# A change to a kernel

A Trainium2 kernel in Tile for eight cores. Each change is traced through the code before it is run; then its result is given, and at the end why.

## The inputs

From the reference program:

~~~python
D_MODEL = 1024
BATCH = 1
SEQ = 512
DEPTH = 1
HEAD_DIM = 64
ATTN_SCALE = HEAD_DIM ** -0.5
QBLK = 128
A_HEADS = 8
A_LATENT = 128
IDX_HEADS = 8
IDX_DIM = 64
IDX_SCALE = (IDX_HEADS * IDX_DIM) ** -0.5
TOPK_MAX = 256
B_HEADS = 4
C_GROUPS = ((128, 1), (512, 4), (2048, 16))
C_HEADS_PER_GROUP = 4
C_HEADS = C_HEADS_PER_GROUP * len(C_GROUPS)
N_BUCKETS = 32
MAX_DISTANCE = 2048
N_BIAS_HEADS = A_HEADS + B_HEADS + C_HEADS
D_FF = -(-8 * D_MODEL // (3 * 256)) * 256
N_BRANCH = 3
IN_SPLITS = (A_HEADS * HEAD_DIM, A_LATENT, IDX_HEADS * IDX_DIM, IDX_DIM, IDX_HEADS,
             B_HEADS * 2 * HEAD_DIM, B_HEADS * 2 * HEAD_DIM, B_HEADS * 2 * HEAD_DIM,
             C_HEADS * HEAD_DIM, C_HEADS * HEAD_DIM, C_HEADS * HEAD_DIM,
             D_MODEL, D_MODEL, D_MODEL)
IN_WIDTH = sum(IN_SPLITS)
EPS = 1e-6
kernel_name = 'hybrid_dsa_diff_dilated_gated_block'
_drawn_inputs = setup_float32
def setup_float32(seed: int = 0) -> dict:
    key = jax.random.key(0)
    ks = jax.random.split(key, 24)
    f32 = jnp.float32
    nrm = lambda k, shape, s: jax.random.normal(k, shape, f32) * s
    gain = lambda k, shape: 1.0 + 0.02 * jax.random.normal(k, shape, f32)
    L, D = DEPTH, D_MODEL
    return {
        'x': nrm(ks[0], (BATCH, SEQ, D), 1.0),
        'c': nrm(ks[1], (BATCH, D), 1.0),
        'w_ada': nrm(ks[2], (L, D, 6 * D), D ** -0.5),
        'b_ada': nrm(ks[3], (L, 6 * D), 0.02),
        'g_norm1': gain(ks[4], (L, D)),
        'w_in': nrm(ks[5], (L, D, IN_WIDTH), D ** -0.5),
        'w_uk': nrm(ks[6], (L, A_HEADS, HEAD_DIM, A_LATENT), HEAD_DIM ** -0.5),
        'w_uv': nrm(ks[7], (L, A_HEADS, A_LATENT, HEAD_DIM), A_LATENT ** -0.5),
        'g_kv': gain(ks[8], (L, A_LATENT)),
        'lam_q1': nrm(ks[9], (L, HEAD_DIM), 0.1),
        'lam_k1': nrm(ks[10], (L, HEAD_DIM), 0.1),
        'lam_q2': nrm(ks[11], (L, HEAD_DIM), 0.1),
        'lam_k2': nrm(ks[12], (L, HEAD_DIM), 0.1),
        'g_subln': gain(ks[13], (L, 2 * HEAD_DIM)),
        'w_branch_a': nrm(ks[14], (L, A_HEADS * HEAD_DIM, D), (A_HEADS * HEAD_DIM) ** -0.5),
        'w_branch_b': nrm(ks[15], (L, B_HEADS * 2 * HEAD_DIM, D), (B_HEADS * 2 * HEAD_DIM) ** -0.5),
        'w_branch_c': nrm(ks[16], (L, C_HEADS_PER_GROUP * HEAD_DIM, D), (C_HEADS_PER_GROUP * HEAD_DIM) ** -0.5),
        'w_out': nrm(ks[17], (L, D, D), D ** -0.5),
        'g_norm2': gain(ks[18], (L, D)),
        'w_gate_up': nrm(ks[19], (L, D, 2 * D_FF), D ** -0.5),
        'w_down': nrm(ks[20], (L, D_FF, D), D_FF ** -0.5),
        'rel_bias': nrm(ks[21], (N_BUCKETS, N_BIAS_HEADS), 0.5),
        'g_final': gain(ks[22], (D,)),
    }
def setup_float32(seed=0):
    import zlib
    import numpy as np
    out = dict(_drawn_inputs(seed))
    spreads = {}
    factors = {'g_norm1': 4.097,
     'g_kv': 8.0,
     'lam_q1': 22.987,
     'lam_k1': 34.566,
     'lam_k2': 40.128,
     'g_subln': 28.778,
     'g_norm2': 4.641,
     'g_final': 8.138,
     'lam_q2': 8.0}
    for name, (base, spread) in spreads.items():
        noise = np.random.default_rng([zlib.crc32(name.encode()), seed]).standard_normal(out[name].shape)
        drawn = base * np.exp(spread * noise) if base else spread * noise
        out[name] = __import__('jax').numpy.asarray(drawn.astype(out[name].dtype))
    for name, factor in factors.items():
        out[name] = (out[name] * factor).astype(out[name].dtype)
    return out
def setup_inputs():
    return {k: jnp.asarray(v).astype(jnp.bfloat16) for k, v in setup_float32(0).items()}
~~~

## The kernel

This version passes the check below.

~~~python
import math
import numpy as np
import ml_dtypes
from concourse import mybir
import concourse.bass as bass
F32, BF, FH = mybir.dt.float32, mybir.dt.bfloat16, mybir.dt.float16
ACTF = mybir.ActivationFunctionType
ALU = mybir.AluOpType
RG = [list(range(8))]
NEG = -30000.0
EPS = 1e-6
def input_shard_spec():
    return {}
def _bucket(d):
    n = np.maximum(d, 0)
    nf = np.maximum(n, 1).astype(np.float32)
    lg = 16 + (np.log(nf / np.float32(16)) / np.float32(math.log(128)) * 16).astype(np.int32)
    return np.where(n < 16, n, np.minimum(lg, 31))
def _tables():
    oh = np.zeros((8, 33, 2560), np.float32)
    sm = np.zeros((8, 128, 256), np.float32)
    for r in range(8):
        y = np.arange(1024)
        d = 511 + r - y
        cols = []
        cols.append((d, d >= 0))
        cols.append((d, (d >= 0) & (d <= 128)))
        for g in range(2):
            dd = 4 * (126 + r // 4 - np.arange(256))
            ok = (dd >= 0) if g == 0 else (dd >= 0) & (dd % 16 == 0)
            cols.append((dd, ok))
        d = np.concatenate([c[0] for c in cols])
        ok = np.concatenate([c[1] for c in cols])
        b = np.where(ok, _bucket(d), 32)
        oh[r, b, np.arange(2560)] = 1.0
        p = np.arange(128)
        tq = 8 * (p % 64) + r
        f = (p // 64)[:, None] * 256 + np.arange(256)[None]
        sm[r] = np.where(f <= tq[:, None], -f * 1e-30, -1e30)
    cst = np.zeros((128, 448), np.float32)
    cst[:, :128] = np.eye(128)
    cst[:, 128:192] = np.concatenate([np.eye(64), np.eye(64)])
    for q in range(128):
        cst[63 - q % 64, 192 + q] = 1.0
        cst[16 * (q // 16) + 15 - q % 16, 320 + q] = 1.0
    return oh.astype(ml_dtypes.bfloat16), sm, cst.astype(ml_dtypes.bfloat16)
def kernel(tc, ins, outs):
    nc = tc.nc
    V, A, T, G, S = nc.vector, nc.scalar, nc.tensor, nc.gpsimd, nc.sync
    oh_np, sm_np, cst_np = _tables()
    oh_d = nc.inline_tensor(oh_np.reshape(8 * 33, 2560), name="ohtab")
    sm_d = nc.inline_tensor(sm_np.reshape(8 * 128, 256), name="smtab")
    cst_d = nc.inline_tensor(cst_np, name="csttab")
    LN = nc.dram_tensor("lines_nat", [16, 1024], BF)
    LG = nc.dram_tensor("lines_g", [4, 512], BF)
    with tc.sbuf_pool(name="cst", bufs=1) as cp, tc.sbuf_pool(name="wk", bufs=2) as wk, tc.psum_pool(name="ps", bufs=1) as pp:
        SHARE = dict(rl4="s7", junk="wo", jva="wbr", jvb="wgu", xtt="s1", yo="s1", hT="s3", h2="s3", wa2="s4", yrr="s4", oh="s5", wd="s5",
                     lin="s6", x1="s6", wa1="s7", acts="s7", qa="s8", bqo="s9", mg0="s9", bko="s10", mg1="s10",
                     cqo="s11", mg2="s11", cko="s12", sq2="s12", vud="s13", h2o="s13", ckd="s14",
                     xo="s16", xa="s16", gt2bc="s17", dg2="s19", wg1="s17", x2="s17", w1="s18", xTo="s18", zo="s19", of="s19",
                     vo="s20", sqf="s20", sm="s21", olT="s21")
        def sb(shape, dt, name):
            return cp.tile(shape, dt, name=name, tag=SHARE.get(name, name))
        def ps(name, dt=F32, n=512, tag="mm"):
            return pp.tile([128, n], dt, name=name, tag=tag, bufs={"mm": 4, "pt": 2, "acc": 2}[tag])
        def mm(out, l, r, start=True, stop=True):
            i = T.matmul(out, lhsT=l, rhs=r, start=start, stop=stop, skip_group_check=True)
            if pin[0]:
                tc.keep_in_program_order(i)
        pin = [False]
        heads = {}
        def ch(key, ins):
            if key in heads:
                tc.add_manual_dep(ins.ins, heads[key], mybir.DependencyInfo(mybir.DependencyClass.NoSync, mybir.DependencyReason.DATA), reason="issue order")
            heads[key] = ins.ins.name
            return ins
        def busy(l, r, n):
            w = ps("bz", tag="acc")
            for _ in range(n):
                mm(w[:], l, r)
        _ev = [0]
        def evac(out, in_, scale=None, eng=None):
            _ev[0] ^= 1
            e = eng or (A if _ev[0] else V)
            if e is A:
                if scale is None:
                    A.copy(out, in_)
                else:
                    A.mul(out, in_, scale)
            else:
                if scale is None:
                    V.tensor_copy(out, in_)
                else:
                    V.tensor_scalar_mul(out, in_, scale)
        def tau(t):
            return t[:].rearrange("p (s i) -> p s i", s=8)
        def tau_ps(ap):
            return ap.rearrange("p (i s) -> p s i", s=8)
        n_ag = [0]
        def bcast(pairs):
            outs_ = [p[0] for p in pairs]
            n_ag[0] += 1
            with tc.collective(replica_groups=RG, shared_outs=outs_, sems=len(pairs), stream=n_ag[0]) as cc:
                incs = []
                for k, (o, i, pat, kind) in enumerate(pairs):
                    kw = {"repeat": pat} if kind == "g" else {"rearrange": pat}
                    if "ii" in pat:
                        kw["sizes"] = {"j": 4, "ii": 16}
                    incs.append(cc.remote_dma_broadcast_einops(o, i, remote_sem=cc.sems[k], **kw))
                for k, (o, i, pat, kind) in enumerate(pairs):
                    cc.wait_inc(cc.sems[k], incs[k], acquire=[o])
        def gate(dst, src, eng=None):
            if eng is G:
                G.tensor_copy(dst, src)
            elif eng is A:
                A.copy(dst, src)
            else:
                V.tensor_copy(dst, src)
        def ld(**kw):
            tc.keep_in_program_order(S.dma_start(**kw))
        w_in = ins["w_in"][0].rearrange("(k p) n -> p k n", p=128)
        w_ada = ins["w_ada"][0].rearrange("(k p) n -> p k n", p=128)
        rows = sb([81, 128], BF, "rows")
        ld(out=rows[0:8, :], in_=ins["c"][:, :].rearrange("o (k p) -> (o k) p", p=128))
        cst = sb([128, 448], BF, "cst")
        ld(out=cst[:], in_=cst_d[:, :])
        xtt = sb([128, 4, 1024], BF, "xtt")
        xt = [xtt[:, a, :] for a in range(4)]
        xv = ins["x"][0].rearrange("(i s) d -> s i d", s=8)
        for a in range(4):
            if a == 2:
                pid = nc.partition_id()
                wa1 = sb([128, 8, 256], BF, "wa1")
                ld(out=wa1[:], in_=w_ada[:, :, bass.ds(pid * 256, 256)])
            ld(out=xt[a], in_=ins["x"][0, 128 * a:128 * a + 128, :])
        ld(out=rows[8:56, :], in_=ins["b_ada"][:, :].rearrange("o (k p) -> (o k) p", p=128))
        ld(out=rows[56:64, :], in_=ins["g_norm1"][:, :].rearrange("o (k p) -> (o k) p", p=128))
        ld(out=rows[64:72, :], in_=ins["g_norm2"][:, :].rearrange("o (k p) -> (o k) p", p=128))
        ld(out=rows[72:80, :], in_=ins["g_final"][:].rearrange("(k p) -> k p", p=128))
        ld(out=rows[80:81, :], in_=ins["g_subln"][:, :])
        wg1 = sb([128, 8, 128], BF, "wg1")
        ld(out=wg1[:, :, 0:64], in_=w_in[:, :, bass.ds(pid * 64, 64)])
        ld(out=wg1[:, :, 64:128], in_=w_in[:, :, bass.ds(pid * 64 + 640, 64)])
        sm = sb([128, 256], F32, "sm")
        G.dma_start(out=sm[:], in_=sm_d[bass.ds(pid * 128, 128), :])
        tab = sb([33, 56], BF, "tab")
        V.memset(tab[:], 0.0)
        V.memset(tab[32:33, :], NEG)
        G.dma_start(out=tab[0:32, 0:24], in_=ins["rel_bias"][:, :])
        oh = sb([33, 2560], BF, "oh")
        G.dma_start(out=oh[:], in_=oh_d[bass.ds(pid * 33, 33), :])
        gkv = sb([64, 128], BF, "gkv")
        G.dma_start(out=gkv[:], in_=ins["g_kv"][:, :].broadcast_to([64, 128]))
        lamv = sb([128, 4, 64], BF, "lamv")
        for k, n in enumerate(("lam_q1", "lam_k1", "lam_q2", "lam_k2")):
            G.dma_start(out=lamv[:, k, :], in_=ins[n][:, :].broadcast_to([128, 64]))
        warm = sb([128, 1], F32, "warm")
        V.memset(warm[:], 0.0)
        A.activation(warm[:], warm[:], ACTF.Exp)
        idb = cst[:, 0:128]
        fb = cst[:, 192:320]
        fa = cst[:, 320:448]
        onesb = sb([128, 128], BF, "onesb")
        V.memset(onesb[:], 1.0 / 128)
        onesk = sb([128, 128], BF, "onesk")
        V.memset(onesk[:], 1.0 / 1024)
        idh = sb([128, 192], FH, "idh")
        V.tensor_copy(idh[:], cst[:, 0:192])
        idH = idh[:, 0:128]
        epst = sb([128, 1], F32, "epst")
        V.memset(epst[:], EPS)
        mh = sb([128, 4], F32, "mh")
        V.memset(mh[:], -0.5)
        def rpow(out, in_, eps=None):
            A.activation(out, in_, ACTF.Abs_reciprocal_sqrt, bias=epst[0:out.shape[0], :])
        one1 = sb([128, 1], F32, "one1")
        V.memset(one1[:], 1.0)
        def preload(f, src):
            return A.activation(warm[0:1], src, f, scale=0.0, bias=one1[0:1])
        def mod_mm(w, n, name):
            pm = ps("pm" + name, tag="acc")
            for q in range(n):
                for k in range(8):
                    mm(pm[:, q:q + 1], w[:, k, q * 128:q * 128 + 128], cact[:, k:k + 1], k == 0, k == 7)
            ml = sb([128, n], F32, "ml" + name)
            V.tensor_scalar_mul(ml[:], pm[:, 0:n], 0.5)
            return ml
        def mod_ag(ml, n, name):
            mo = sb([128, 8, n], F32, "mo" + name)
            bcast([(mo[:], ml[:], "R p f -> S p R f", "g")])
            return mo
        pin[0] = True
        with tc.high_priority():
            pvt = ps("pvt", BF, 512, "pt")
            T.transpose(pvt[:, 0:8], rows[0:8, :], idb[0:8, 0:8])
            ct = sb([128, 8], F32, "ct")
            V.tensor_copy(ct[:], pvt[:, 0:8])
            cth = sb([128, 8], F32, "cth")
            A.activation(cth[:], ct[:], ACTF.Tanh, scale=0.5)
            cact = sb([128, 8], FH, "cact")
            V.scalar_tensor_tensor(out=cact[:], in0=cth[:], scalar=1.0, in1=ct[:], op0=ALU.add, op1=ALU.mult)
            ml1 = mod_mm(wa1, 2, "a")
            mo1 = mod_ag(ml1, 2, "a")
        tc.keep_in_program_order(preload(ACTF.Abs_reciprocal_sqrt, cth[0:1, 0:1]))
        busy(onesk[:], wa1[:, 0:2, :].rearrange("p k n -> p (k n)"), 7)
        pvt2 = ps("pvt2", BF, 512, "pt")
        T.transpose(pvt2[:, 0:81], rows[:], idb[0:81, 0:81])
        vt = sb([128, 81], F32, "vt")
        V.tensor_copy(vt[:], pvt2[:, 0:81])
        w1 = sb([128, 8, 200], BF, "w1")
        tc.keep_in_program_order(G.tensor_copy(w1[0:1, 0, 0:1], ml1[0:1, 0:1]))
        gfb = sb([128, 512], BF, "gfb")
        idf = sb([128, 128], F32, "idf")
        tc.keep_in_program_order(G.tensor_copy(idf[:], cst[:, 0:128]))
        pairm = sb([128, 128], F32, "pairm")
        for u in range(2):
            tc.keep_in_program_order(G.tensor_copy(pairm[:, 64 * u:64 * u + 64], cst[:, 128:192]))
        ck1 = sb([96, 8, 128], FH, "ck1")
        tc.keep_in_program_order(G.memset(ck1[64:96], 0.0))
        cqz = sb([96, 3, 8, 64], FH, "cqz")
        tc.keep_in_program_order(G.memset(cqz[:], 0.0))
        reps = sb([128, 2, 4, 128], BF, "reps")
        for half in range(2):
            for j in range(4):
                tc.keep_in_program_order(G.tensor_copy(reps[:, half, j, :].rearrange("p (h i) -> p h i", h=8),
                              idb[:, None, 64 * half + 16 * j:64 * half + 16 * j + 16].broadcast_to([128, 8, 16])))
        ld(out=w1[:, :, 0:128], in_=w_in[:, :, 512:640])
        ld(out=w1[:, :, 128:200], in_=w_in[:, :, 1152:1224])
        wg3 = sb([128, 8, 128], BF, "wg3")
        ld(out=wg3[:, :, 0:64], in_=w_in[:, :, bass.ds(pid * 64 + 1224, 64)])
        ld(out=wg3[:, :, 64:128], in_=w_in[:, :, bass.ds(pid * 64 + 1736, 64)])
        qa = sb([128, 512], FH, "qa")
        wv = sb([128, 8, 160], BF, "wv")
        ld(out=wv[:, :, 0:64], in_=w_in[:, :, bass.ds(pid * 64 + 2248, 64)])
        for q, g in enumerate((0, 1, 2)):
            ld(out=wv[:, :, 64 + 32 * q:96 + 32 * q], in_=w_in[:, :, bass.ds(pid * 32 + 4296 + 256 * g, 32)])
        wuk = sb([64, 8, 128], BF, "wuk")
        ld(out=wuk[:], in_=ins["w_uk"][0].rearrange("h d c -> d h c"))
        wg4 = sb([128, 8, 192], BF, "wg4")
        for t, base in enumerate((2760, 3528)):
            for q, g in enumerate((1, 2, 0)):
                ld(out=wg4[:, :, 96 * t + 32 * q:96 * t + 32 * q + 32],
                            in_=w_in[:, :, bass.ds(pid * 32 + base + 256 * g, 32)])
        wz = sb([128, 8, 3, 128], BF, "wz")
        ld(out=wz[:].rearrange("p k b n -> p k (b n)"), in_=w_in[:, :, bass.ds(pid * 384 + 5064, 384)])
        ss = sb([128, 4], F32, "ss")
        rx = sb([128, 4], F32, "rx")
        junk = sb([128, 1024], FH, "junk")
        jv = [sb([128, 1024], FH, "jva"), sb([128, 1024], FH, "jvb")]
        dgx = sb([128, 4, 128], FH, "dgx")
        for a in range(4):
            if a % 2 == 0:
                tc.keep_in_program_order(A.activation(junk[:], xt[a], ACTF.Square, scale=1.0 / 32, accum_out=ss[:, a:a + 1]))
            else:
                j2 = jv[a // 2]
                V.tensor_tensor_reduce(out=j2[:], in0=xt[a], in1=xt[a], scale=1.0 / 1024, scalar=0.0, op0=ALU.mult, op1=ALU.add, accum_out=ss[:, a:a + 1])
            rpow(rx[:, a:a + 1], ss[:, a:a + 1])
            V.tensor_scalar_mul(dgx[:, a, :], idH, rx[:, a:a + 1])
        mod1 = sb([128, 16], F32, "mod1")
        V.tensor_add(mod1[:], mo1[:].rearrange("p r f -> p (r f)"), vt[:, 8:24])
        a1 = sb([128, 8], F32, "a1")
        V.scalar_tensor_tensor(out=a1[:], in0=mod1[:, 8:16], scalar=1.0, in1=vt[:, 56:64], op0=ALU.add, op1=ALU.mult)
        hT = sb([128, 8, 512], FH, "hT")
        for k in range(8):
            pt = ps("pt", tag=("mm" if k % 2 else ("pt" if k < 4 else "acc")))
            for a in range(4):
                mm(pt[:, a * 128:a * 128 + 128], xt[a][:, k * 128:k * 128 + 128], dgx[:, a, :])
            if k % 2 == 0:
                A.activation(hT[:, k, :], pt[:], ACTF.Identity, bias=mod1[:, k:k + 1], scale=a1[:, k:k + 1])
            else:
                V.tensor_scalar(out=hT[:, k, :], in0=pt[:], scalar1=a1[:, k:k + 1], scalar2=mod1[:, k:k + 1], op0=ALU.mult, op1=ALU.add)
        pg = ps("pg1")
        for k in range(8):
            mm(pg[:], wg1[:, k, :], hT[:, k, :], k == 0, k == 7)
        hTo = sb([128, 8, 64], FH, "hTo")
        V.tensor_copy(hTo[:], hT[:, :, bass.DynSlice(pid, 64, step=8)])
        po = ps("po", tag="acc")
        for k in range(8):
            mm(po[64:128, 200:264], w1[:, k, 128:192], hTo[:, k, :], k == 0, k == 7)
        A.copy(tau(qa)[:, 0:4], tau_ps(pg[:])[:, 0:4])
        V.tensor_copy(tau(qa)[:, 4:8], tau_ps(pg[:])[:, 4:8])
        kxo = sb([128, 64], FH, "kxo")
        V.tensor_copy(kxo[64:128, :], po[64:128, 200:264])
        rq = sb([128, 8, 64], FH, "rq")
        ikx = sb([128, 8, 64], FH, "ikx")
        bcast([(rq[:], qa[:], "R p (S i) -> S p R i", "a"),
               (ikx[64:128], kxo[64:128, :], "R p i -> S p R i", "g")])
        lin = sb([128, 1024], BF, "lin")
        pl = ps("pl")
        for c in range(4):
            mm(pl[32 * c:32 * c + 32, :], tab[:, 0:32], oh[:, c * 512:c * 512 + 512])
        V.tensor_copy(lin[:, 0:512], pl[:])
        pl = ps("pl")
        for g in range(2):
            mm(pl[0:32, 256 * g:256 * g + 256], tab[:, 16 + 4 * g:48 + 4 * g], oh[:, 2048 + 256 * g:2304 + 256 * g])
        V.tensor_copy(lin[0:32, 512:1024], pl[0:32, :])
        pin[0] = False
        for c in range(2):
            ld(out=LN[0:12, 512 * c:512 * c + 512], in_=lin[32 * c:32 * c + 12, 0:512])
        for c in range(2):
            ld(out=LN[12:16, 512 * c:512 * c + 512], in_=lin[76 + 32 * c:80 + 32 * c, 0:512])
        ld(out=LG[:, :], in_=lin[0:4, 512:1024])
        for k in range(8):
            mm(po[0:64, 0:200], hTo[:, k, :], w1[:, k, :], k == 0, k == 7)
        for k in range(8):
            mm(po[64:128, 192:200], hTo[:, k, :], w1[:, k, 192:200], k == 0, k == 7)
        iws = sb([128, 4], F32, "iws")
        pow4 = po[:, 192:200].rearrange("p (a b) -> p a b", b=2)
        for h2 in range(2):
            V.tensor_scalar_mul(iws[64 * h2:64 * h2 + 64, :], pow4[64 * h2:64 * h2 + 64, :, h2], 512 ** -0.5)
        wsel = sb([128, 4, 64], FH, "wsel")
        for p in range(4):
            V.tensor_scalar_mul(wsel[:, p, :], idh[:, 128:192], iws[:, p:p + 1])
        skv = sb([64, 1], F32, "skv")
        rkv = sb([64, 1], F32, "rkv")
        junk2 = sb([64, 128], F32, "junk2")
        A.activation(junk2[:], po[0:64, 0:128], ACTF.Square, scale=128 ** -0.5, accum_out=skv[:])
        rpow(rkv[:], skv[:])
        kvo = sb([64, 128], FH, "kvo")
        V.scalar_tensor_tensor(out=kvo[:], in0=po[0:64, 0:128], scalar=rkv[:], in1=gkv[:], op0=ALU.mult, op1=ALU.mult)
        ptk = ps("ptk", FH, 512, "pt")
        T.transpose(ptk[:, 0:64], kvo[:], idH[0:64, 0:64])
        kvxo = sb([128, 64], FH, "kvxo")
        A.copy(kvxo[:], ptk[:, 0:64])
        kvx = sb([128, 8, 64], FH, "kvx")
        kvn = sb([128, 4, 128], FH, "kvn")
        def nat(ap, n):
            return ap[:, :, 0:n // 8].rearrange("p s i -> p i s")
        lj = sb([128, 64], F32, "lj")
        ls = sb([128, 2], F32, "ls")
        for k in range(2):
            tc.keep_in_program_order(V.tensor_tensor_reduce(out=lj[:], in0=lamv[:, 2 * k, :], in1=lamv[:, 2 * k + 1, :], scale=1.0, scalar=0.0, op0=ALU.mult, op1=ALU.add, accum_out=ls[:, k:k + 1]))
        bBC = sb([128, 8, 512], BF, "bBC")
        gate(bBC[0:1, 0, 0:1], qa[0:1, 0:1], A)
        V.memset(bBC[64:128], 0.0)
        ld(out=bBC[0:64], in_=bass.AP(tensor=LN, offset=1024 * 8 + 7, ap=[[8, 64], [1024, 8], [1, 512]]))
        bG = sb([128, 8, 128], BF, "bG")
        V.memset(bG[64:128], 0.0)
        ld(out=bG[0:64], in_=bass.AP(tensor=LG, offset=0, ap=[[2, 64], [256, 8], [1, 128]]))
        xo = sb([64, 1024], BF, "xo")
        ld(out=xo[:], in_=xv[bass.ds(pid, 1)].rearrange("o i d -> (o i) d"))
        bA = sb([128, 512], BF, "bA")
        for h in range(8):
            ld(out=bA[16 * h:16 * h + 16, :], in_=bass.AP(tensor=LN, offset=1024 * h + 7, ap=[[8, 16], [1, 512]]))
        wuv = sb([128, 8, 64], BF, "wuv")
        ld(out=wuv[:], in_=ins["w_uv"][0].rearrange("h c e -> c h e"))
        pg = ps("pg3")
        for k in range(8):
            mm(pg[:], wg3[:, k, :], hT[:, k, :], k == 0, k == 7)
        bqo = sb([64, 512], FH, "bqo")
        bko = sb([64, 512], FH, "bko")
        pss = ps("pss", tag="acc")
        rl4 = sb([128, 4, 512], FH, "rl4")
        rls = []
        for hp in range(4):
            pi = ps("pi", tag=("mm" if hp % 2 else "pt"))
            for h2 in range(2):
                mm(pi[64 * h2:64 * h2 + 64, :], rq[64:128, 2 * hp + h2, :], nat(ikx[64:128], 512))
            rl = rl4[:, hp, :]
            if hp in (0, 2):
                A.activation(rl, pi[:], ACTF.Relu)
            else:
                V.tensor_scalar_max(rl, pi[:], 0.0)
            rls.append(rl)
        for hp in range(4):
            for half in range(2):
                mm(pss[64 * half:64 * half + 64, 0:256], wsel[:, hp, :], rls[hp][:, half * 256:half * 256 + 256], hp == 0, hp == 3)
        sc = sb([128, 256], F32, "sc")
        V.tensor_add(sc[:], pss[:, 0:256], sm[:])
        top = sb([128, 128], F32, "top")
        scw = [sb([128, 256], F32, f"scw{k}") for k in range(2)]
        cur = sc
        for it in range(16):
            V.max(out=top[:, 8 * it:8 * it + 8], in_=cur[:])
            if it < 15:
                nxt = scw[it % 2]
                V.match_replace(out=nxt[:], in_to_replace=top[:, 8 * it:8 * it + 8], in_values=cur[:], imm_value=-3e38)
                cur = nxt
        topb = sb([64, 128], F32, "topb")
        V.tensor_copy(topb[:], top[64:128, :])
        mrg = sb([64, 128], F32, "mrg")
        V.tensor_max(mrg[:], top[0:64, :], topb[:, ::-1])
        thr = sb([128, 1], F32, "thr")
        V.tensor_reduce(out=thr[0:64, :], in_=mrg[:], axis=mybir.AxisListType.X, op=ALU.min)
        V.tensor_copy(thr[64:128, :], thr[0:64, :])
        mk = sb([128, 256], BF, "mk")
        V.tensor_scalar(out=mk[:], in0=sc[:], scalar1=thr[:], scalar2=NEG, op0=ALU.is_lt, op1=ALU.mult)
        evac(tau(bqo), tau_ps(pg[0:64, :]), 0.125, eng=A)
        evac(bko[:], pg[64:128, :], eng=A)
        pv = ps("pv")
        for j in range(4):
            for k in range(8):
                mm(pv[:, 96 * j:96 * j + 96], hT[:, k, 128 * j:128 * j + 128], wv[:, k, 0:96], k == 0, k == 7)
        vo = sb([128, 4, 64], FH, "vo")
        vco = sb([128, 4, 32], FH, "vco")
        pv3 = pv[:, 0:384].rearrange("p (j e) -> p j e", j=4)
        A.copy(vo[:], pv3[:, :, 0:64])
        A.copy(vco[:], pv3[:, :, 64:96])
        bq = sb([64, 8, 64], FH, "bq")
        kk = sb([96, 8, 512], FH, "kk")
        bk = kk[0:64]
        va = sb([128, 4, 8, 64], FH, "va")
        vc = sb([128, 4, 8, 32], FH, "vc")
        bcast([(bq[:], bqo[:], "R p (S i) -> S p R i", "a"),
               (bk, bko[:], "R p t -> S p R t", "g"),
               (va[:], vo[:], "R p j e -> S p j R e", "g"),
               (vc[:], vco[:], "R p j e -> S p j R e", "g"),
               (kvx[:], kvxo[:], "R p i -> S p R i", "g"),
               (kvn[:], kvo[:], "R (j ii) c -> S (ii R) j c", "g")])
        pgq = ps("pg4q")
        for k in range(8):
            mm(pgq[0:96, :], wg4[:, k, 0:96], hT[:, k, :], k == 0, k == 7)
        cqo = sb([96, 512], FH, "cqo")
        evac(tau(cqo), tau_ps(pgq[0:96, :]), 0.125, eng=A)
        pgk = ps("pg4k")
        for k in range(8):
            mm(pgk[0:96, :], wg4[:, k, 96:192], hT[:, k, :], k == 0, k == 7)
        cko = sb([96, 512], FH, "cko")
        evac(cko[64:96, :], pgk[64:96, :], eng=A)
        ckd = sb([64, 8, 128], FH, "ckd")
        for w in range(2):
            evac(ckd[:, 4 * w:4 * w + 4, :], pgk[0:64, :].rearrange("p (m u) -> p u m", u=4), eng=A)
        pu = ps("pu")
        for u in range(4):
            for k in range(8):
                mm(pu[:, 64 * u:64 * u + 64], hT[:, k, u::4], wv[:, k, 96:160], k == 0, k == 7)
        vud = sb([128, 8, 2, 32], FH, "vud")
        for w in range(2):
            evac(vud[:, 4 * w:4 * w + 4, :].rearrange("p u g e -> p (u g e)"), pu[:, 0:256], eng=A)
        cq = sb([96, 8, 64], FH, "cq")
        vu = sb([128, 2, 8, 32], FH, "vu")
        bcast([(cq[:], cqo[:], "R p (S i) -> S p R i", "a"),
               (kk[64:96], cko[64:96, :], "R p t -> S p R t", "g"),
               (ck1[0:64], ckd[:], "R p S t -> S p R t", "a"),
               (vu[:], vud[:], "R p S g e -> S p g R e", "a")])
        wa2 = sb([128, 8, 512], BF, "wa2")
        tc.keep_in_program_order(G.tensor_copy(wa2[0:1, 0, 0:1], cq[0:1, 0, 0:1]))
        for g in range(3):
            tc.keep_in_program_order(G.tensor_copy(cqz[32 * g:32 * g + 32, g], cq[32 * g:32 * g + 32]))
        ql = sb([128, 4, 8, 16], FH, "ql")
        pq = ps("pq", tag="pt")
        for h in range(8):
            mm(pq[:, 64 * h:64 * h + 64], wuk[:, h, :], rq[0:64, h, :])
        A.mul(ql[:], pq[:].rearrange("c (h j i) -> c j h i", h=8, j=4), 0.125)
        ld(out=wa2[:], in_=w_ada[:, :, bass.ds(pid * 512 + 2048, 512)])
        wba = sb([128, 10, 1024], BF, "wbr")
        ld(out=wba[:, 4:8, :], in_=ins["w_branch_b"][0].rearrange("(k p) n -> p k n", p=128))
        ld(out=wba[:, 8:10, :], in_=ins["w_branch_c"][0].rearrange("(k p) n -> p k n", p=128))
        ld(out=wba[:, 0:4, :], in_=ins["w_branch_a"][0].rearrange("(k p) n -> p k n", p=128))
        wo = sb([128, 8, 1024], BF, "wo")
        w_out = ins["w_out"][0].rearrange("(k p) n -> p k n", p=128)
        wgu = sb([128, 8, 2, 352], BF, "wgu")
        w_gu = ins["w_gate_up"][0].rearrange("(k p) n -> p k n", p=128)
        wd = sb([128, 3, 1024], BF, "wd")
        zo = sb([128, 8, 3, 64], FH, "zo")
        def z_proj(b):
            pz = ps("pz")
            for k in range(8):
                mm(pz[:], wz[:, k, b, :], hT[:, k, :], k == 0, k == 7)
            A.activation(zo[:, :, b, :], tau_ps(pz[:]), ACTF.Tanh, scale=0.5)
        le = sb([128, 2], F32, "le")
        tc.keep_in_program_order(A.activation(le[:], ls[:], ACTF.Exp))
        nlam = sb([128, 1], F32, "nlam")
        V.tensor_sub(nlam[:], le[:, 1:2], le[:, 0:1])
        V.tensor_scalar_add(nlam[:], nlam[:], -(0.8 - 0.6))
        s0 = sb([128, 1], F32, "s0")
        V.scalar_tensor_tensor(out=s0[:], in0=le[:, 0:1], scalar=1.0, in1=le[:, 1:2], op0=ALU.add, op1=ALU.add)
        V.reciprocal(s0[:], s0[:])
        lamw = sb([128, 1], F32, "lamw")
        V.tensor_copy(lamw[0:64], s0[0:64])
        V.tensor_mul(lamw[64:128], nlam[64:128], s0[64:128])
        epsb = sb([128, 1], F32, "epsb")
        V.tensor_scalar(out=epsb[:], in0=s0[:], scalar1=s0[:], scalar2=EPS, op0=ALU.mult, op1=ALU.mult)
        gsl = sb([128, 1], F32, "gsl")
        V.tensor_scalar_mul(gsl[:], vt[:, 80:81], 1.0 - (0.8 - 0.6))
        oT = sb([128, 10, 64], FH, "oT")
        obT = ps("obT", tag="acc")
        olT = sb([128, 8, 4, 16], FH, "olT")
        def soft_a(parts, sep=False):
            n = len(parts)
            mx = wk.tile([128, 2], F32, name="mx", tag="mx", bufs=4)
            for q, (pap, o, w) in enumerate(parts):
                ch("V", V.tensor_reduce(out=mx[:, q:q + 1], in_=pap, axis=mybir.AxisListType.X, op=ALU.max, negate=True))
            if n == 2 and not sep:
                ch("V", V.tensor_tensor(out=mx[:, 0:1], in0=mx[:, 0:1], in1=mx[:, 1:2], op=ALU.min))
            P = wk.tile([128, 768], FH, name="P", tag="P", bufs=3)
            sm_ = wk.tile([128, 2], F32, name="sme", tag="sme", bufs=4)
            for q, (pap, o, w) in enumerate(parts):
                e = q if sep else 0
                ch("A", A.activation(P[:, o:o + w], pap, ACTF.Exp, bias=mx[:, e:e + 1], accum_out=sm_[:, q:q + 1]))
            return P, sm_, n, sep
        def soft_b(P, sm_, k, sep, mult):
            if k == 2 and not sep:
                ch("V", V.tensor_add(sm_[:, 0:1], sm_[:, 0:1], sm_[:, 1:2]))
            rs = wk.tile([128, 2], F32, name="rs", tag="rs", bufs=4)
            n = 2 if sep else 1
            ch("V", V.reciprocal(rs[:, 0:n], sm_[:, 0:n]))
            dgs = []
            for e in range(n):
                dg = wk.tile([128, 128], FH, name="dg", tag="dg", bufs=4)
                if mult is None:
                    ch("V", V.tensor_scalar_mul(dg[:], idH, rs[:, e:e + 1]))
                else:
                    ch("V", V.tensor_scalar(out=dg[:], in0=idH, scalar1=rs[:, 0:1], scalar2=mult, op0=ALU.mult, op1=ALU.mult))
                dgs.append(dg)
            return P, dgs
        def ptr(P, dg, nb):
            PT = wk.tile([128, 6, 128], FH, name="PT", tag="PT", bufs=3)
            for b0 in range(0, nb, 4):
                w = min(4, nb - b0)
                pT = ps("pT", tag="pt")
                for b in range(w):
                    mm(pT[:, b * 128:b * 128 + 128], P[:, (b0 + b) * 128:(b0 + b) * 128 + 128], dg[1 if len(dg) == 2 and b == nb - 1 else 0][:])
                ch("A", A.copy(PT[:, b0:b0 + w, :].rearrange("p a b -> p (a b)"), pT[:, 0:128 * w]))
            return PT
        def b_logits(h):
            pb = ps("pb")
            mm(pb[:], fb[0:64], bBC[0:64, h, :], True, False)
            for m in range(2):
                mm(pb[64 * m:64 * m + 64, :], bq[:, 2 * h + m, :], bk[:, 2 * h + m, :], False, m == 1)
            return [(pb[:], 0, 512)], 512, lamw[:]
        def b_out(h, PT):
            for m in range(2):
                for b in range(4):
                    mm(obT[:, 64 * h:64 * h + 64], va[:, b, 2 * h:2 * h + 2, :].rearrange("p r e -> p (r e)"), PT[:, b, 64 * m:64 * m + 64],
                       m == 0 and b == 0, m == 1 and b == 3)
        def b_norm0():
            sqb = sb([128, 256], BF, "sqb")
            ch("A", A.activation(sqb[:], obT[:, 0:256], ACTF.Square))
            return sqb
        def b_norm1(sqb):
            pbs = ps("pbs", tag="pt")
            for hh in range(4):
                mm(pbs[0:64, hh:hh + 1], sqb[:, 64 * hh:64 * hh + 64], onesb[:, 0:1])
            bs = sb([64, 4], F32, "bs")
            V.tensor_scalar(out=bs[:], in0=pbs[0:64, 0:4], scalar1=epsb[0:64], scalar2=None, op0=ALU.add)
            rb = sb([64, 4], F32, "rb")
            tc.keep_in_program_order(G.tensor_tensor(out=rb[:], in0=bs[:], in1=mh[0:64, 0:4], op=ALU.pow))
            dgb = sb([64, 4, 64], F32, "dgb")
            for hh in range(4):
                G.tensor_scalar(out=dgb[:, hh, :], in0=cst[0:64, 0:64], scalar1=rb[:, hh:hh + 1], scalar2=None, op0=ALU.mult)
            o64 = sb([64, 128], F32, "o64")
            V.memset(o64[:], 1.0)
            return dgb, o64
        def b_norm2(dgb, o64):
            prb = ps("prb", tag="pt")
            mm(prb[:, 0:256], o64[:], dgb[:].rearrange("p h q -> p (h q)"))
            V.tensor_scalar_mul(oT[:, 4:8, :].rearrange("p a b -> p (a b)"), obT[:, 0:256], gsl[:])
            def scale():
                ch("V", V.tensor_mul(oT[:, 4:8, :].rearrange("p a b -> p (a b)"), oT[:, 4:8, :].rearrange("p a b -> p (a b)"), prb[:, 0:256]))
            return scale
        def c_logits(hp):
            pc0 = ps("pc0")
            pc1 = ps("pc1")
            for h2 in range(2):
                hh = 2 * hp + h2
                r0 = 64 * h2
                mm(pc0[r0:r0 + 64, :], fb[:, 0:64], bBC[:, 4 + hh, :], True, False)
                for d in range(2):
                    R = 2 * hh + d
                    mm(pc0[r0:r0 + 64, :], cqz[:, 2, R, :], kk[:, R, :], False, d == 1)
                for g in range(2):
                    mm(pc1[r0:r0 + 64, 128 * g:128 * g + 128], fb[:, 0:64], bG[:, 2 * hh + g, :], True, False)
                    for d in range(2):
                        R = 2 * hh + d
                        mm(pc1[r0:r0 + 64, 128 * g:128 * g + 128], cqz[:, g, R, :], ck1[:, R, :], False, d == 1)
            return [(pc0[:], 0, 512), (pc1[:, 0:256], 512, 256)], 768, None
        def c_out(hp, PT):
            poc = ps("poc", tag="acc")
            for h2 in range(2):
                hh = 2 * hp + h2
                for b in range(6):
                    vv = (vc[:, b, 2 * hh:2 * hh + 2, :] if b < 4 else vu[:, b - 4, 2 * hh:2 * hh + 2, :]).rearrange("p a b -> p (a b)")
                    mm(poc[64 * h2:64 * h2 + 64, 0:64], vv, PT[:, b, 64 * h2:64 * h2 + 64], b == 0, b == 5)
            (V.tensor_copy(oT[:, 8 + hp, :], poc[:, 0:64]))
        def a_parts(js):
            o = 0
            for j in js:
                yield j, o, 128 * (j + 1)
                o += 128 * (j + 1)
        def a_logits(js):
            pa = ps("pa")
            for j, o, n in a_parts(js):
                mm(pa[:, o:o + n], fa, bA[:, 128 * (3 - j):512], o == 0, False)
                mm(pa[:, o:o + n], ql[:, j].rearrange("c h i -> c (h i)"), nat(kvx, n), False, False)
                n0 = min(n, 256)
                mm(pa[:, o:o + n0], reps[:, 0, j, :], mk[:, 0:n0], False, j < 2)
                if n > 256:
                    mm(pa[:, o + 256:o + n], reps[:, 1, j, :], mk[:, 0:n - 256], False, True)
            return [(pa[:, o:o + n], o, n) for j, o, n in a_parts(js)], pa, None, js
        def a_out(js, PT):
            pol = ps("pol", tag="acc")
            for j, o, n in a_parts(js):
                c = 128 * (j - js[-1])
                for b in range(j + 1):
                    mm(pol[:, c:c + 128], kvn[:, b, :], PT[:, o // 128 + b, :], b == 0, b == j)
            n = len(js)
            ch("V", V.tensor_copy(olT[:, :, js[-1]:js[-1] + n, :], pol[:, 0:128 * n].rearrange("c (j h i) -> c h j i", h=8, j=n)))
        mgs = {}
        pbrs = {}
        def branch_mm(b, d0=0, d1=8):
            k0, k1 = ((0, 4), (4, 8), (8, 10))[b]
            if d0 == 0:
                pbrs[b] = ps("pbr")
            pbr = pbrs[b]
            for dt in range(d0, d1):
                for k in range(k0, k1):
                    mm(pbr[:, 64 * dt:64 * dt + 64], wba[:, k, dt * 128:dt * 128 + 128], oT[:, k, :], k == k0, k == k1 - 1)
        def branch_ev(b):
            mg = sb([128, 512], FH, f"mg{b}")
            ch("V", V.scalar_tensor_tensor(out=mg[:].rearrange("p (r i) -> p r i", r=8), in0=zr[:].rearrange("p r q i -> p (r q) i")[:, 8 * b:8 * b + 8, :], scalar=1.0,
                                   in1=pbrs[b][:].rearrange("p (r i) -> p r i", r=8), op0=ALU.add, op1=ALU.mult))
            mgs[b] = mg
        units = [(b_logits, b_out, h, 4) for h in range(4)] + [(c_logits, c_out, hp, 6) for hp in range(2)] + [(a_logits, a_out, js, nb) for js, nb in (((3,), 4), ((2,), 3), ((1, 0), 3))]
        st = {}
        nu = len(units)
        pin[0] = True
        sf, pts = {}, {}
        zr = sb([128, 8, 3, 64], FH, "zr")
        for s_ in range(nu + 3):
            if s_ == 0:
                z_proj(0)
            if s_ == 1:
                xTo = sb([128, 8, 64], F32, "xTo")
                px = ps("px", BF, 512, "pt")
                for k in range(8):
                    T.transpose(px[:, 64 * k:64 * k + 64], xo[:, k * 128:k * 128 + 128], idb[0:64, 0:64])
                A.copy(xTo[:].rearrange("p k i -> p (k i)"), px[:])
            if s_ == 5:
                ml2 = mod_mm(wa2, 4, "b")
                mo2 = mod_ag(ml2, 4, "b")
                tc.keep_in_program_order(G.tensor_copy(wo[0:1, 0, 0:1], ml2[0:1, 0:1]))
                for q in range(2):
                    ld(out=wo[:, 4 * q:4 * q + 4, :], in_=w_out[:, 4 * q:4 * q + 4, :])
                for t in range(2):
                    ld(out=wgu[:, :, t, :], in_=w_gu[:, :, bass.ds(pid * 352 + 2816 * t, 352)])
                for q in range(3):
                    m = 128 if q < 2 else 96
                    ld(out=wd[0:m, q, :], in_=ins["w_down"][0, bass.ds(pid * 352 + 128 * q, m), :])
                for u in range(2):
                    ld(out=gfb[64 * u:64 * u + 64, :], in_=ins["g_final"][None, 512 * u:512 * u + 512].broadcast_to([64, 512]))
            u = s_ - 2
            if 1 <= s_ <= nu:
                v = st[s_ - 1]
                sf[s_ - 1] = (*soft_a(v[0], len(v) == 4 and len(v[3]) == 2), v[2])
            if s_ < nu:
                st[s_] = units[s_][0](units[s_][2])
            if s_ in (1, 2):
                z_proj(s_)
            if s_ == 3:
                bcast([(zr[:], zo[:], "R p S b i -> S p R b i", "a")])
            if s_ == 10:
                sb_ = soft_b(*sf[8])
                b_norm3()
                pts[8] = ptr(*sb_, units[8][3])
                u = -1
            if s_ == 7:
                bn = b_norm1(bn)
            if s_ >= 3:
                units[s_ - 3][1](units[s_ - 3][2], pts[s_ - 3])
            if s_ == 10:
                branch_ev(2)
                branch_mm(1, 0, 4)
            if s_ == 11:
                branch_mm(1, 4, 8)
            if s_ == 6:
                bn = b_norm0()
            if s_ == 9:
                branch_mm(2)
                b_norm3 = b_norm2(*bn)
            if 0 <= u < nu:
                pts[u] = ptr(*soft_b(*sf[u]), units[u][3])
        branch_ev(1)
        V.tensor_add(mgs[1][:], mgs[1][:], mgs[2][:])
        mod2 = sb([128, 32], F32, "mod2")
        tc.keep_in_program_order(V.tensor_add(mod2[:], mo2[:].rearrange("p r f -> p (r f)"), vt[:, 24:56]))
        gt1 = sb([128, 8], F32, "gt1")
        V.tensor_scalar_mul(gt1[:], mod2[:, 0:8], 0.5)
        a2 = sb([128, 8], F32, "a2")
        V.scalar_tensor_tensor(out=a2[:], in0=mod2[:, 16:24], scalar=1.0, in1=vt[:, 64:72], op0=ALU.add, op1=ALU.mult)
        gt2 = sb([128, 8], F32, "gt2")
        V.tensor_scalar_mul(gt2[:], mod2[:, 24:32], 0.5)
        sh2 = sb([128, 8], FH, "sh2")
        V.tensor_copy(sh2[:], mod2[:, 8:16])
        gt2bc = sb([128, 1024], FH, "gt2bc")
        pin[0] = False
        dg2 = sb([128, 8, 128], FH, "dg2")
        for k in range(8):
            G.tensor_scalar(out=dg2[:, k, :], in0=idH, scalar1=gt2[:, k:k + 1], scalar2=None, op0=ALU.mult)
        poa = ps("poa", tag="acc")
        for h in range(8):
            mm(poa[64 * (h % 2):64 * (h % 2) + 64, 64 * (h // 2):64 * (h // 2) + 64], wuv[:, h, :], olT[:, h, :, :].rearrange("c j i -> c (j i)"))
        evac(oT[:, 0:4, :].rearrange("p a b -> p (a b)"), poa[:, 0:256])
        preload(ACTF.Abs_reciprocal_sqrt, olT[0:1, 0, 0, 0:1])
        pfb = ps("pfb", tag="pt")
        def fb_mm(ft):
            m = 128 if ft < 2 else 96
            for t in range(2):
                for k in range(8):
                    mm(pfb[0:m, 2 * ft + t:2 * ft + t + 1], wgu[:, k, t, 128 * ft:128 * ft + m], sh2[:, k:k + 1], k == 0, k == 7)
        branch_mm(0)
        branch_ev(0)
        V.tensor_add(mgs[0][:], mgs[0][:], mgs[1][:])
        mgv = mgs[0][:].rearrange("p (k i) -> p k i", k=8)
        x1 = sb([128, 8, 64], F32, "x1")
        def resid(out, p, dts, g, base):
            for q, dt in enumerate(dts):
                ch("V", V.scalar_tensor_tensor(out=out[:, dt, :], in0=p[:, 64 * q:64 * q + 64], scalar=g[:, dt:dt + 1], in1=base[:, dt, :], op0=ALU.mult, op1=ALU.add))
        for q in range(2):
            px1 = ps("px1")
            for dt in range(4 * q, 4 * q + 4):
                for k in range(8):
                    mm(px1[:, 64 * (dt % 4):64 * (dt % 4) + 64], wo[:, k, dt * 128:dt * 128 + 128], mgv[:, k, :], k == 0, k == 7)
            resid(x1, px1, range(4 * q, 4 * q + 4), gt1, xTo)
        xa = sb([128, 8, 64], F32, "xa")
        pys = ps("pys", tag="pt")
        def x1_tok(dh, q):
            for kk_ in (2 * q, 2 * q + 1):
                mm(pys[64 * dh:64 * dh + 64, 128 * kk_:128 * kk_ + 128], x1[:, 4 * dh + kk_, :], idf[:], kk_ == 0, False)
        pin[0] = True
        sq = sb([128, 8, 64], BF, "sq2")
        pst = ps("pst", tag="acc")
        for q in range(2):
            A.activation(sq[:, 4 * q:4 * q + 4], x1[:, 4 * q:4 * q + 4], ACTF.Square)
            for k in range(4 * q, 4 * q + 4):
                mm(pst[:, 0:64], onesk[:], sq[:, k, :], k == 0, k == 7)
            if q == 0:
                fb_mm(0)
        pb = ps("pr", tag="acc")
        rpow(pb[:, 0:64], pst[:, 0:64])
        for q in range(2):
            ch("V", V.tensor_tensor(out=xa[:, 4 * q:4 * q + 4], in0=x1[:, 4 * q:4 * q + 4], in1=a2[:, 4 * q:4 * q + 4, None].broadcast_to([128, 4, 64]), op=ALU.mult))
        h2o = sb([128, 8, 64], FH, "h2o")
        for q in range(2):
            ch("V", V.tensor_tensor(out=h2o[:, 4 * q:4 * q + 4], in0=xa[:, 4 * q:4 * q + 4], in1=pb[:, None, 0:64].broadcast_to([128, 4, 64]), op=ALU.mult))
        preload(ACTF.Tanh, pb[0:1, 0:1])
        h2 = sb([128, 8, 8, 64], FH, "h2")
        bcast([(h2[:, :, 4 * q:4 * q + 4, :], h2o[:, 4 * q:4 * q + 4, :], "R p k i -> S p R k i", "g") for q in range(2)])
        fb_mm(1)
        fb_mm(2)
        x1_tok(0, 0)
        x1_tok(1, 0)
        for q in range(2):
            pgb = ps("pgb", tag="mm")
            mm(pgb[:], onesb[:], dg2[:, 4 * q:4 * q + 4].rearrange("p k n -> p (k n)"))
            ch("V", V.tensor_scalar_mul(gt2bc[:, 512 * q:512 * q + 512], pgb[:], 128.0))
        busy(onesk[:], wba[:, 0, 0:512], 5)
        fbias = sb([128, 6], F32, "fbias")
        A.copy(fbias[:, 0:4], pfb[:, 0:4])
        A.copy(fbias[0:96, 4:6], pfb[0:96, 4:6])
        fbh = sb([128, 6], F32, "fbh")
        A.mul(fbh[:, 0:4], pfb[:, 0:4], 0.5)
        A.mul(fbh[0:96, 4:6], pfb[0:96, 4:6], 0.5)
        for ft in range(3):
            m = 128 if ft < 2 else 96
            V.tensor_mul(wd[0:m, ft, :], wd[0:m, ft, :], gt2bc[0:m, :])
        acts = sb([128, 3, 512], BF, "acts")
        gu = {}
        def ffn_mm(ft, k0, k1):
            m = 128 if ft < 2 else 96
            if k0 == 0:
                gu[ft] = (ps("pgt"), ps("put"))
            for t in range(2):
                for k in range(k0, k1):
                    mm(gu[ft][t][0:m, :], wgu[:, k, t, 128 * ft:128 * ft + m], h2[:, :, k, :], k == 0, k == 7)
        def ffn_act(ft):
            m = 128 if ft < 2 else 96
            pgt, put = gu[ft]
            th = wk.tile([128, 768], FH, name="th", tag="P", bufs=3)[:, 0:512]
            A.activation(th[0:m, :], pgt[0:m, :], ACTF.Tanh, scale=0.5, bias=fbh[0:m, 2 * ft:2 * ft + 1])
            g1 = wk.tile([128, 512], F32, name="g1", tag="g1", bufs=1)
            A.activation(g1[0:m, :], pgt[0:m, :], ACTF.Identity, bias=fbias[0:m, 2 * ft:2 * ft + 1])
            tg = wk.tile([128, 512], F32, name="tg", tag="lg", bufs=1)
            V.scalar_tensor_tensor(out=tg[0:m, :], in0=th[0:m, :], scalar=1.0, in1=g1[0:m, :], op0=ALU.add, op1=ALU.mult)
            V.scalar_tensor_tensor(out=acts[0:m, ft, :], in0=put[0:m, :], scalar=fbias[0:m, 2 * ft + 1:2 * ft + 2], in1=tg[0:m, :], op0=ALU.add, op1=ALU.mult)
        ffn_mm(0, 0, 4)
        ffn_mm(1, 0, 4)
        for ft in range(2):
            ffn_mm(ft, 4, 8)
            ffn_act(ft)
        ffn_mm(2, 0, 8)
        ffn_act(2)
        preload(ACTF.Abs_reciprocal_sqrt, acts[0:1, 2, 0:1])
        yo = sb([128, 2, 8, 256], BF, "yo")
        yrr = sb([128, 2, 8, 256], BF, "yrr")
        for q in range(2):
            for sp in range(2):
                pyy = [ps("py"), ps("py")]
                for fts in ((0, 1), (2,)):
                    for s2 in (0, 1):
                        for e in range(2):
                            o = 64 * (4 * sp + 2 * s2 + e)
                            for ft in fts:
                                m = 128 if ft < 2 else 96
                                for dh in range(2):
                                    mm(pyy[s2][64 * dh:64 * dh + 64, 256 * e:256 * e + 256], acts[0:m, ft, o:o + 64],
                                       wd[0:m, ft, 512 * dh + 256 * q:512 * dh + 256 * q + 256], ft == 0 and e == 0, ft == 2)
                for s2 in (0, 1):
                    evac(yo[:, q, 4 * sp + 2 * s2:4 * sp + 2 * s2 + 2, :].rearrange("p a b -> p (a b)"), pyy[s2][:])
            bcast([(yrr[:, q], yo[:, q], "R p S d -> S p R d", "a")])
        x2 = sb([128, 512], F32, "x2")
        sqf = sb([128, 512], BF, "sqf")
        ssf = sb([128, 2], F32, "ssf")
        psf = ps("psf", tag="acc")
        fo = sb([128, 2, 256], BF, "fo")
        for q in range(2):
            hs = slice(256 * q, 256 * q + 256)
            for R in range(8):
                mm(pys[:, hs], idb, yrr[:, q, R], False, R == 7)
            A.activation(sqf[:, hs], pys[:, hs], ACTF.Square, scale=1.0 / 32, accum_out=ssf[:, q:q + 1])
            V.tensor_mul(x2[:, hs], pys[:, hs], gfb[:, hs])
            if q == 0:
                x1_tok(0, 1)
                x1_tok(1, 1)
            mm(psf[:, 0:1], pairm[:], ssf[:, q:q + 1], q == 0, q == 1)
        rsf = sb([128, 1], F32, "rsf")
        rpow(rsf[:], psf[:, 0:1])
        A.mul(fo[:, 0], x2[:, 0:256], rsf[:])
        V.tensor_scalar_mul(fo[:, 1], x2[:, 256:512], rsf[:])
        fin = sb([128, 2, 8, 256], BF, "fin")
        ov = outs[0][0].rearrange("(i r) (u q c) -> u q i r c", r=8, u=2, q=2)
        bcast([(fin[:, q], fo[:, q], "R p f -> S p R f", "g") for q in range(2)])
        for q in range(2):
            S.dma_start(out=ov[0, q], in_=fin[0:64, q])
            A.dma_start(out=ov[1, q], in_=fin[64:128, q])
~~~

## The check

Each version is built for the chip and then run in the instruction-level simulator with its race detector on. The run must end, and the outputs must be finite and agree with the reference within bounds. A version can fail by a data race, a semaphore race, a deadlock, NaN or inf, wrong values, a read of memory that it has not written, or a refusal by the build. The simulator fills memory that was never written with NaN and refuses most reads of bytes that still belong to an earlier tile. Tile gives a tile its slot at its first write; tiles of one tag take their slots in the order in which the code first writes them, while other ready work may be reordered; a deadlock over slots is found when the kernel is built.

## Change 1, to the kernel above

~~~diff
--- before.py
+++ after.py
@@ -3,6 +3,8 @@
 import ml_dtypes
 from concourse import mybir
 import concourse.bass as bass
+from concourse.libnrt import ArmIdentity
+from concourse.kernels.custom_comms.operand import get_peer_info
 F32, BF, FH = mybir.dt.float32, mybir.dt.bfloat16, mybir.dt.float16
 ACTF = mybir.ActivationFunctionType
 ALU = mybir.AluOpType
@@ -819,7 +821,19 @@
         V.tensor_scalar_mul(fo[:, 1], x2[:, 256:512], rsf[:])
         fin = sb([128, 2, 8, 256], BF, "fin")
         ov = outs[0][0].rearrange("(i r) (u q c) -> u q i r c", r=8, u=2, q=2)
-        bcast([(fin[:, q], fo[:, q], "R p f -> S p R f", "g") for q in range(2)])
+        with tc.collective(replica_groups=RG, shared_outs=[fin[:]], sems=2, stream=n_ag[0] + 1) as cc:
+            for arm in tc.SwitchCoreId([mybir.EngineType.Pool]):
+                rank = arm.logical % 8
+                peers = {ArmIdentity(128 * arm.node_id_4 + k, n=512).logical: ArmIdentity(128 * arm.node_id_4 + k, n=512).pa
+                         for k in range(8 * (int(arm) % 128 // 8), 8 * (int(arm) % 128 // 8) + 8)}
+                base = arm.logical - rank
+                to = get_peer_info(arm.pa, peers[base])
+                for q in range(2):
+                    cc.remote_dma(fin[:, q, rank], fo[:, q], remote_sem=cc.sems[q], pid=to.peer_pid, routing_id=to.peer_routing_id, dma_engine_mask=to.peer_dma_mask)
+                if rank == 0:
+                    for q in range(2):
+                        n = sum(bin(get_peer_info(peers[base + r], peers[base]).peer_dma_mask).count("1") for r in range(8))
+                        cc.wait_inc(cc.sems[q], n, acquire=[fin[:, q]])
         for q in range(2):
             S.dma_start(out=ov[0, q], in_=fin[0:64, q])
             A.dma_start(out=ov[1, q], in_=fin[64:128, q])
~~~

### Trace

1. The diff, in order.
 - Hunk 1 adds two imports, `ArmIdentity` and `get_peer_info`. They touch no buffer.
 - Hunk 2 removes the last `bcast([(fin[:, q], fo[:, q], "R p f -> S p R f", "g") ...])`. That was a collective with two semaphores, one broadcast per half `q`, and one `wait_inc` per half with `acquire=[o]`, executed on every core.
 - Hunk 2 adds a `tc.collective` with `shared_outs=[fin[:]]`, `sems=2` and `stream=n_ag[0] + 1`. Inside it is a Pool `SwitchCoreId` with one arm per core. Each arm issues two `cc.remote_dma` calls into `fin[:, q, rank]`. Only the arm with `rank == 0` executes two `wait_inc` calls.
 - The four output DMAs after it are unchanged, and they read `fin[0:64, q]` and `fin[64:128, q]`.

2. Shapes. `fin` is [128, 2, 8, 256] BF, so `fin[:, q, rank]` is [128, 256], 512 bytes per partition. `fo` is [128, 2, 256] BF, so `fo[:, q]` is [128, 256]. Source and destination agree in shape and dtype. At rank 0 the destination begins at byte 4096*q of the partition row, at rank 3 at 4096*q + 1536, and at rank 7 at 4096*q + 3584. The slices are disjoint and end at 8192 bytes, which is the whole tile. No slice runs past the row, and no PSUM operand is involved.

3. Stream number. Does `n_ag[0] + 1` repeat an earlier one? Each `bcast` increments `n_ag[0]` first and then uses it, so the last value used is `n_ag[0]` itself. The next integer is therefore new, and it equals the number the removed call would have taken. The suspicion closes.

4. Who receives. For physical group 0 the range is `range(0, 8)`, so `peers` holds eight logical ids. `base = arm.logical - rank` is the logical id of rank 0 in the group.
 - In the arm with rank 0, `to = get_peer_info(arm.pa, peers[base])` names the core itself.
 - In the arm with rank 3, `base` is again rank 0's id, so `to` is rank 0.
 - In the arm with rank 7, `to` is again rank 0.
 Every `pid=to.peer_pid` therefore selects core 0's copy of `fin`. The slot index is the sender's rank, so core 0 collects slots 0 to 7 for q = 0 and q = 1.

5. Does the order of slots on core 0 match the output? `ov` is `"(i r) (u q c) -> u q i r c"` with r = 8, so `ov[0, q]` is [64, 8, 256] with r second. `fin[0:64, q]` is [64, 8, 256] with rank second. The removed pattern "R p f -> S p R f" also put the sender R at that place. Core 0's contents match.

6. Semaphore counts on core 0. For each q, `n` sums the number of set bits in `peer_dma_mask` over r = 0..7 toward `peers[base]`. Each sender uses the mask that `get_peer_info(arm.pa, peers[base])` gives it, so the sum covers the masks actually sent. The Trainium skill's page on DMA says each participating engine's last descriptor posts a +1 after that engine's data. A sum of engine counts over the eight senders fits that rule. The body of `remote_dma` is not printed, so the exact increment is not fixed by the printed lines. Each half has its own semaphore, `cc.sems[q]`, so arrivals of half 1 cannot satisfy the wait of half 0.

7. Ordering of the source. `fo[:, 0]` is written by `A.mul(fo[:, 0], ...)` and `fo[:, 1]` by `V.tensor_scalar_mul(fo[:, 1], ...)`. The remote DMA names `fo[:, q]` as its input operand inside the Tile context, so that dependency is visible to Tile. Nothing rewrites `fo` afterwards, so there is no later overwrite of the source.

8. Now `fin` on the other seven cores: who writes it? The name occurs in four kinds of line: `fin = sb(...)`, the collective's `shared_outs`, the `cc.remote_dma` destination, and the four output DMAs. No memset or copy targets it. `SHARE` has no entry for `fin`, so its tag is its own name with one slot and no aliased writer.
 - On core 0, eight remote writes per half land.
 - On core 3, the arm sends `fo[:, 0]` and `fo[:, 1]` to core 0. No arm sends to core 3, because step 4 showed every `to` is rank 0. Core 3 does not fill its own slot 3 either: its only write goes to core 0's `fin[:, q, 3]`.
 - On core 7, the same holds.
 On cores 1 to 7 all 8192 bytes per partition of `fin` stay unwritten.

9. Do those cores read it? The output loop sits outside the `SwitchCoreId` block, at the level of `with tc.collective`, and carries no rank condition. For q = 0 and q = 1 every core issues `S.dma_start(out=ov[0, q], in_=fin[0:64, q])` and `A.dma_start(out=ov[1, q], in_=fin[64:128, q])`. On cores 1 to 7 no `wait_inc` holds these reads, and no amount of waiting would bring data. Each of these cores reads 128 partitions of bytes that no instruction has written, which the simulator holds as NaN, to store them over its whole output.

10. Can a shared output hide this? If all eight cores stored to one DRAM output, seven of them would store unwritten bytes over the same region. If each core has its own output, seven outputs are unwritten bytes. Only a check that ignores both the reads and the outputs of cores 1 to 7 would let it through. The stated check counts a read of memory not written as a failure, and no printed line limits it to core 0. `input_shard_spec()` returns an empty dictionary and selects no core.

11. Does a deadlock come first? Cores 1 to 7 have no `wait_inc` in their arms. Core 0 waits for sends that every arm issues unconditionally before its `if rank == 0`. No cycle is visible. The collective's own ready handshake is not printed.

12. Weighing. Addresses, stream number and core 0's gather stand up; the count in step 6 remains dependent on unseen library code. The certain fault is steps 8 and 9: on seven cores the final DMAs read `fin` with no writer, on every schedule. The forecast is a read of never-written memory, with some doubt as to whether only core 0's output counts.

Verdict before the run: it reads memory that it has not written, or goes out of bounds (chance of passing: 24 in 100).

### Result

The version read memory that it had not written, or went out of bounds.

~~~text
concourse.bass_interp.WorkerFailure: Worker process crashed during simulation: 2 (exit code 1), 3 (exit code 1), 4 (exit code 1), 5 (exit code 1), 6 (exit code 1), 7 (exit code 1), 8 (exit code 1)
Worker 2 raised RuntimeError: Attempt to read data for sbuf tensor fin_1654 (id: 208) accessed memory that's uninitialized
(The other workers' errors are in this exception's `raised`, and on stderr.)
~~~

## Why change 1 failed

Another version passed the same check. Against the failing version:

~~~diff
--- before.py
+++ after.py
@@ -283,6 +283,8 @@
         V.tensor_copy(tau(qa)[:, 4:8], tau_ps(pg[:])[:, 4:8])
         kxo = sb([128, 64], FH, "kxo")
         V.tensor_copy(kxo[64:128, :], po[64:128, 200:264])
+        fin = sb([128, 2, 8, 256], BF, "fin")
+        G.memset(fin[:], 0.0)
         rq = sb([128, 8, 64], FH, "rq")
         ikx = sb([128, 8, 64], FH, "ikx")
         bcast([(rq[:], qa[:], "R p (S i) -> S p R i", "a"),
@@ -819,7 +821,6 @@
         rpow(rsf[:], psf[:, 0:1])
         A.mul(fo[:, 0], x2[:, 0:256], rsf[:])
         V.tensor_scalar_mul(fo[:, 1], x2[:, 256:512], rsf[:])
-        fin = sb([128, 2, 8, 256], BF, "fin")
         ov = outs[0][0].rearrange("(i r) (u q c) -> u q i r c", r=8, u=2, q=2)
         with tc.collective(replica_groups=RG, shared_outs=[fin[:]], sems=2, stream=n_ag[0] + 1) as cc:
             for arm in tc.SwitchCoreId([mybir.EngineType.Pool]):
~~~

Every arm computes `to = get_peer_info(arm.pa, peers[base])`, and `base = arm.logical - rank` is rank 0 of the group. All sixteen `cc.remote_dma` calls (eight senders, two halves) therefore land in rank 0's `fin[:, q, rank]`. On the other seven cores nothing writes `fin`, yet the unguarded last loop reads it there, as in `S.dma_start(out=ov[0, q], in_=fin[0:64, q])`. The message fits: workers 2 to 8 fail, seven of eight, and worker 2 names `fin_1654`. The removed `bcast` protected these reads by pushing every slice to every core.

The rule, that unwritten memory may as a rule not be read, comes from the stated check and the message.

The repair moves `fin = sb(...)` earlier and adds `G.memset(fin[:], 0.0)`, which every core runs. Seven cores then store zeros instead of unwritten bytes. This silences the check; it brings them no result. Since that version passes, their outputs are evidently not compared.

On a chip (not run) the read itself likely does nothing but copy leftover SBUF bytes to those seven outputs, while rank 0's gather is untouched. So only the checker objects, provided nobody uses the seven outputs.

The trace in hindsight. Steps 4, 8 and 9 decided it: every `to` is rank 0, and the reads carry no rank condition. Step 9 is false in "On cores 1 to 7 no `wait_inc` holds these reads": the reads follow the join, so they wait for the largest count over the arms, which the join pads on those cores. The wait passes and brings no data, so the finding stands. Step 1 is false in "Only the arm with `rank == 0` executes two `wait_inc` calls": by default the call only declares a count and executes nothing. The same holds for its "executed on every core" of the removed call. Step 8 is false in "The name occurs in four kinds of line": `acquire=[fin[:, q]]` in `cc.wait_inc` is a fifth. That line writes nothing, so the finding that `fin` has no writer on those cores stands. Step 6 left the increment of `remote_dma` open; the passing version uses the same count and ends. Step 12's doubt is settled: the check tolerates zeros on seven cores, but not an unwritten read.

To carry over. When a broadcast to all cores is replaced by sends to one, list for each other core who writes the destination tile, then look for reads of it outside the per-core arms.
